# A change to a kernel

A Trainium2 kernel in Tile. Each change is traced through the code before it is run; then its result is given, and at the end why.

## The inputs

From the reference program:

~~~python
D_MODEL = 2048
BATCH = 1
SEQ = 256
DEPTH = 2
GRID_W = 64
N_BRANCH = 4
BRANCH_W = D_MODEL // N_BRANCH
SHORT_CONV = 3
HEAD_DIM = 64
N_Q_HEADS = BRANCH_W // HEAD_DIM
N_KV_HEADS = 2
KV_W = N_KV_HEADS * HEAD_DIM
Q_BLOCK = 128
ROPE_THETA = 10000.0
RWKV_N = 64
RWKV_H = BRANCH_W // RWKV_N
DECAY_LORA = 96
ICLR_LORA = 96
LONG_CONV = 31
RMS_EPS = 1e-6
GN_EPS = 64e-5
LN_EPS = 1e-5
SPLIT_SIZES = (
    BRANCH_W, BRANCH_W, BRANCH_W, BRANCH_W,
    BRANCH_W, KV_W, KV_W, BRANCH_W,
    BRANCH_W, BRANCH_W, BRANCH_W, BRANCH_W,
    BRANCH_W, BRANCH_W, BRANCH_W,
    N_BRANCH * D_MODEL,
)
P_IN = 13 * BRANCH_W + 2 * KV_W + N_BRANCH * D_MODEL
kernel_name = "bidir_parallel_hybrid_conv_gqa_rwkv7_conformer"
_first_inputs = setup_inputs
_narrow_inputs = setup_inputs
~~~

The reference program's inputs, by name, type and shape:

~~~text
x: float32 [1, 256, 2048]
norm_g: float32 [2, 2048]
w_in: float32 [2, 2048, 15104]
b_gate: float32 [2, 4, 2048]
conv_a_w: float32 [2, 3, 512]
q_norm_g: float32 [2, 64]
k_norm_g: float32 [2, 64]
w0: float32 [2, 2, 512]
w_lora_a: float32 [2, 2, 2048, 96]
w_lora_b: float32 [2, 2, 96, 512]
a0: float32 [2, 2, 512]
a_lora_a: float32 [2, 2, 2048, 96]
a_lora_b: float32 [2, 2, 96, 512]
mu_rkv: float32 [2, 2, 3, 512]
k_k: float32 [2, 512]
k_a: float32 [2, 512]
r_k: float32 [2, 8, 64]
gn_g: float32 [2, 512]
gn_b: float32 [2, 512]
dw_w: float32 [2, 31, 512]
dw_b: float32 [2, 512]
ln_g: float32 [2, 512]
ln_b: float32 [2, 512]
w_branch: float32 [2, 4, 512, 2048]
w_out: float32 [2, 2048, 2048]
final_norm_g: float32 [2048]
~~~

## The kernel

This version passes the check below. Parts that the changes do not touch are left out, as marked.

~~~python
import math
from contextlib import ExitStack, contextmanager
import numpy as np
import concourse.bass as bass
import concourse.tile as tile
from concourse import mybir
from concourse._compat import with_exitstack
F32 = mybir.dt.float32
F32R = mybir.dt.float32r
AF = mybir.ActivationFunctionType
ALU = mybir.AluOpType
AX = mybir.AxisListType
PSUM = bass.MemoryType.PSUM
DRAM = bass.MemoryType.DRAM
P = 128
D = 2048
S = 256
DEPTH = 2
W = 512
KT = D // P
NT = W // P
CH = 64
NCH = S // CH
LORA = 96
DECAY = math.exp(-0.5)
PAR = {}
# ... lines 27 to 32 left out
NPAR = _n
CST = {}
# ... lines 35 to 40 left out
NCST = _n
NKEEP = CST["bdones"]
C_A, C_B, C_C, C_D = 0, 2048, 2048 + 1280, 2048 + 1280 + 2048
C_G = 13 * W + 256
# ... lines 45 to 52 left out
    def hp(base, i):
        return [base + i * 64 + j for j in range(64)] + [base + (i + 4) * 64 + j for j in range(64)]
# ... lines 55 to 68 left out
TILES = tile_order()
SP, DVE, ACT = mybir.EngineType.SP, mybir.EngineType.DVE, mybir.EngineType.Activation
BR_ORDER = (0, 1, 3, 2)
def stream_order():
    t = lambda *names: [("B",) + x[:2] for n in names for x in TILES if x[0] in n]
    m = lambda br: [("M", br, g) for g in range(8)]
    return ([("L", j, 0) for j in range(3)] + t(("c_k", "c_r", "c_v"), ("k", "v"),
                                                ("q", "b_z", "a_cg", "a_x", "a_bg", "a_z"), ("d_gate", "d_val"))
            + [x for y in zip(m(0), m(1)) for x in y] + t(("d_z",)) + m(3) + t(("c_z",)) + m(2) + [("O", 0, g) for g in range(8)])
STREAM = stream_order()
NCHUNK = sum({"L": 2, "B": 2, "M": 5, "O": 4}[x[0]] for x in STREAM)
class Arena:
    U = 32
    RECENT = 6
    def __init__(self, ap, words):
        self.ap, self.n = ap, words // self.U
        self.when = np.zeros(self.n, np.int64)
        self.used = np.zeros(self.n, bool)
        self.live = {}
        self.tick = 0
        self.peak = 0
# ... lines 90 to 118 left out
    def free(self):
        return int((~self.used).sum()) * self.U
    def put(self, j, m):
        self.tick += 1
        self.used[j:j + m] = False
        self.when[j:j + m] = self.tick
class Side:
    def __init__(self, gen, at, lead):
        self.gen, self.at, self.lead, self.alive = gen, at, lead, True
        self.due = self.want = self.net = 0
        self.purse = self
class Engine:
    def __init__(self, k, name):
        self.k, self.name, self.real = k, name, getattr(k.tc.nc, name)
# ... lines 133 to 167 left out
    def __init__(self, k):
        for n in ("tensor", "vector", "scalar", "gpsimd", "sync"):
            setattr(self, n, Engine(k, n))
class Kern:
    AHEAD = 3
    FAR = 1
    INFL = 1.05
    RAW = 8
    BUSY = 1.2
    SLACK = 0.4
    LEAD = 1.7
    TWAIT = 24.0
    XSTEP = 1.0
    PARTS = 1
    LATE = 3.0
    LEAD_A = 2.0
    LEAD_B = 1.8
    LEAD_D = 1.0
    TAP = 1.0
    DMA = 2.5
    SLABS = 9
    ARENA = (32 + 474 + 32 + 8 - 8 + 16 - 64 + 128 + 16 + 6 - 88 - 16 - 8 - 16 - 32 * FAR - 32 * PARTS - 16) * 32
    def __init__(self, ctx, tc, io):
# ... lines 191 to 197 left out
        pool = lambda name, space=None: ctx.enter_context(
            tc.tile_pool(name=name, bufs=1, space=space) if space else tc.tile_pool(name=name, bufs=1))
        self.cst = pool("cst")
        self.wp = pool("wp")
# ... lines 202 to 207 left out
        self.arena = Arena(self.cst.tile([P, self.ARENA], F32, name="arena"), self.ARENA)
# ... lines 209 to 223 left out
        self.arena.live[id(ap)] = (ap, m, str(shape), j)
        return ap
    def room(self, words):
        e = self.cur
        e.want, e.net = 0, 0
        while self.arena.free() < words + 640 + sum(max(0, x.want - x.net) for x in self.side):
            yield 0.4
        e.want = words
    def f(self, *aps):
        for ap in aps:
            _, m, _, j = self.arena.live.pop(id(ap))
            self.arena.put(j, m)
            if self.cur:
                self.cur.purse.net -= m * Arena.U
    def slab(self, shape, dt=F32):
        self.n += 1
        return self.sp.tile(shape, dt, tag="slab", bufs=self.SLABS, name=f"slab_{self.n}")
    def scratch(self, shape):
        self.n += 1
        return self.dr.tile(shape, F32, name=f"scratch_{self.n}")
    def a1(self):
        return self.a([P, S])
    def psum(self, tag, bufs):
        self.n += 1
        return self.ps.tile([P, 512], F32, tag=tag, bufs=bufs, name=f"{tag}_{self.n}")
    def pside(self):
        self.ring = self.ring[1:] + [self.now + 1.5]
        return self.psum("sd", 4)
    def add(self, gen, lead=None):
        e = Side(gen, self.now, lead or self.LEAD)
        if self.cur:
            e.purse = self.cur.purse
        self.side.append(e)
        return e
    @contextmanager
    def rush(self):
        self.rushing = True
        with self.tc.high_priority():
            yield
        self.rushing = False
    def step(self, e):
        self.due = max(self.now, e.due)
        self.landed = 0.0
        self.cur = e
        c = next(e.gen, None)
        self.cur = None
        e.due = max(self.due, self.landed)
        if c is None:
            e.alive = False
            self.side.remove(e)
        else:
            e.at = self.now + c if c > 0 else e.due + self.SLACK
    def pump(self):
        for e in list(self.side):
            if e.at <= self.now and max(self.clk.values()) - self.now < e.lead and self.ring[-3] <= self.now:
                self.step(e)
    def drain(self, e):
        t = self.now
        e.lead = max(e.lead, self.LATE)
        while e.alive:
            if self.now > t + 300:
                raise RuntimeError(f"{e.gen.__name__} is stuck: {self.arena.free()} words free, "
                                   f"{[(x.gen.__name__, x.want, x.net, x.at) for x in self.side]}")
            self.now += 0.2
            self.pump()
    def consts(self):
        nc = self.nc
        self.c = self.cst.tile([P, NKEEP], F32, name="consts")
        k = lambda n, w: self.c[:, CST[n]:CST[n] + w]
        self.ident, self.ones = k("ident", P), k("ones", P)
        self.cos, self.sin = k("cos", S), k("sin", S)
        self.mlow, self.mup, self.scan, self.i64 = k("mlow", CH), k("mup", CH), k("scan", S), k("i64", CH)
        self.cen = k("cen", P)
        self.par = []
        for l in range(DEPTH):
            t = self.cst.tile([P, NPAR], F32, name=f"par{l}")
            self.par.append(t)
        e = self.cst.tile([P, 4], F32, name="eps")
        for i, v in enumerate((1e-6, 64e-5, 1e-5)):
            nc.gpsimd.memset(e[:, i:i + 1], v)
        self.e_rms, self.e_gn, self.e_ln = (e[:, i:i + 1] for i in range(3))
        def zeros(name, shape):
            t = self.cst.tile(shape, F32, name=name)
            nc.gpsimd.memset(t, 0.0)
            return t
        self.bd = {n: [zeros(f"bd{n}{i}", [P, *shape]) for i in range(m)] for n, m, shape in
                   (("T", 1, (NT * NCH, P)), ("X", 1, (NT * NCH, 32)), ("K", 1, (NCH, P)), ("E", 2, (4, 2, P)), ("M", 2, (2, P)), ("R", 2, (2, P)))}
        self.kz = zeros("kz", [P, 2, S])
        self.bdS = [zeros(f"bdS{i}", [P, P]) for i in range(4)]
        self.nS = 0
        self.rd = self.cst.tile([P, NT, NCH, CH], F32, name="rd")
    def pc(self, name, i=0):
        o = PAR[name] + i
        return self.par[self.l][:, o:o + 1]
    def stream(self):
        for l in range(DEPTH):
            for j in range(NCHUNK):
                yield self.io["w"][l, j]
    def wtile(self, tag, bufs, dt=F32):
        self.n += 1
        return self.wp.tile([P, 1024], dt, tag=tag, bufs=bufs, name=f"{tag}_{self.n}")
    def load(self):
        src = next(self.src, None)
        if src is None:
            return False
        raw = self.wtile("raw", 3 + self.FAR)
        with self.tc.high_priority():
            self.nc.sync.dma_start(raw, src)
        self.raws.append(raw)
        return True
    def fetch(self):
# ... lines 335 to 339 left out
        raw = self.raws.pop(0)
        hi = self.wtile("hi", 3, F32R)
        lo = self.wtile("lo", 2, F32R)
        with self.tc.high_priority():
            nc.scalar.activation(hi, raw, AF.Copy)
            nc.vector.tensor_tensor(lo, raw, hi.bitcast(F32), ALU.subtract)
        self.ready.append((hi, lo))
        return True
    def chunk(self):
        while len(self.ready) < self.AHEAD and self.fetch():
            pass
        return self.ready.pop(0)
    def passes(self, o, w, xs, first, last):
        nc = self.nc
        hi, lo = w
        for i, (c, x) in enumerate(xs):
            nc.tensor.matmul(o, hi[:, c * P:(c + 1) * P], x[:, 0, :], start=first and i == 0, stop=False)
            nc.tensor.matmul(o, hi[:, c * P:(c + 1) * P], x[:, 1, :], start=False, stop=False)
            self.pump()
        for i, (c, x) in enumerate(xs):
            nc.tensor.matmul(o, lo[:, c * P:(c + 1) * P], x[:, 0, :], start=False, stop=last and i == len(xs) - 1)
            self.pump()
    def wide(self, o, w, xs, first, last):
        nc = self.nc
        hi, lo = w
        for i, (c, x) in enumerate(xs):
            nc.tensor.matmul(o, hi[:, c * P:(c + 1) * P], x, start=first and i == 0, stop=False)
            self.pump()
        for i, (c, x) in enumerate(xs):
            nc.tensor.matmul(o[:, 0], lo[:, c * P:(c + 1) * P], x[:, 0, :], start=False, stop=last and i == len(xs) - 1)
            self.pump()
    def tile_b(self, src):
        self.tiles += 1
        o = self.psum(*(("mb", 1) if self.tiles == 4 else ("mg", 3))).rearrange("p (a t) -> p a t", a=2)
        for j in range(2):
            w = self.chunk()
            self.wide(o, w, [(k % 8, src[k // 4][:, k % 4]) for k in range(j * 8, j * 8 + 8)], j == 0, j == 1)
        return o
    def tile_branch(self, y):
        ps = self.psum("mb", 1)
        w = self.chunk()
        for j in range(2):
            self.passes(ps[:, j * S:(j + 1) * S], w, [(j * NT + k, y[:, k]) for k in range(NT)], True, True)
        return ps.rearrange("p (j t) -> p j t", j=2)
    def whole(self, out, ps):
        nc = self.nc
        with self.tc.high_priority():
            nc.scalar.activation(out, ps[:, 1], AF.Copy)
            nc.vector.tensor_tensor(out, ps[:, 0], out, ALU.add)
        return out
    def operand(self):
        return self.slab([P, 4, 2, S], F32R)
    def split(self, hi, lo, src, scale=1.0):
        nc = self.nc
        nc.scalar.activation(hi, src, AF.Copy, scale=scale)
        nc.vector.scalar_tensor_tensor(lo, src, scale, hi.bitcast(F32), ALU.mult, ALU.subtract)
    def new_rstd(self, sums):
        self.rbc = self.a([P, S], True)
        self.rsqrt(sums, 1.0 / D, self.e_rms, self.rbc)
    def first_x(self):
        nc = self.nc
        self.l = 0
        self.xT = [self.operand() for _ in range(4)]
        self.xs = [self.a([P, 4, S], True) for _ in range(4)]
        with self.tc.high_priority(), self.tc.manual_schedule(engines={SP, ACT, DVE}):
            nc.scalar.preload_act_table_set("natural_log")
            self.load()
            nc.sync.dma_start(self.par[0], self.io["par"][0])
            for g in range(4):
                nc.sync.dma_start(self.xs[g], self.io["xT"][:, 4 * g:4 * g + 4, :])
                if g == 1:
                    self.load()
            self.load()
            nc.sync.dma_start(self.c, self.io["cst"][:, :NKEEP])
            self.load()
            nc.sync.dma_start(self.par[1], self.io["par"][1])
            self.fetch()
            sq = None
            for g, xt in enumerate(self.xs):
                for j in range(4):
                    self.split(self.xT[g][:, j, 0, :], self.xT[g][:, j, 1, :], xt[:, j], self.pc("norm_g", 4 * g + j))
                if g == 1:
                    self.fetch()
            for g, xt in enumerate(self.xs):
                s = self.a([P, 4, S])
                nc.scalar.activation(s, xt, AF.Square)
                if g == 0:
                    sq = s
                    self.fetch()
                else:
                    nc.vector.tensor_tensor(sq, sq, s, ALU.add)
                    self.f(s)
            nc.vector.tensor_tensor(sq[:, 0:2], sq[:, 0:2], sq[:, 2:4], ALU.add)
            nc.vector.tensor_tensor(sq[:, 0], sq[:, 0], sq[:, 1], ALU.add)
            sums = self.pside()[:, :S]
            nc.tensor.matmul(sums, self.ones, sq[:, 0], start=True, stop=True)
            self.new_rstd(sums)
            self.f(sq)
# ... lines 438 to 453 left out
    def evac(self, out, ps):
        self.whole(out, ps)
        if self.raw:
            self.nc.vector.tensor_tensor(out, out, self.rbc, ALU.mult)
    def silu2(self, z):
        nc = self.nc
        s, y = self.a([P, S], True), self.a1()
        self.whole(y, z)
        nc.scalar.activation(s, y, AF.Tanh, scale=0.5)
        nc.vector.scalar_tensor_tensor(s, s, 1.0, y, ALU.add, ALU.mult)
        self.f(y)
        return s
    def finish(self, ys, i, y):
        self.split(ys[:, i, 0, :], ys[:, i, 1, :], y)
    def rsqrt(self, ps, scale, eps, out, made=None):
        nc = self.nc
        def after(i, prev, kind):
            self.tc.add_manual_dep(i.ins, prev.ins.name, mybir.DependencyInfo(kind, mybir.DependencyReason.DATA),
                                   reason="tables")
            return i
        sync, order = mybir.DependencyClass.Sync, mybir.DependencyClass.NoSync
        with self.tc.high_priority():
            if made:
                i = after(nc.scalar.preload_act_table_set("natural_log"), made, sync)
# ... lines 478 to 497 left out
    def parts(self, x):
        self.n += 1
        n = int(np.prod(x.shape[1:]))
        t = self.wp.tile([P, 2, 512], F32R, tag="part", bufs=self.PARTS, name=f"part_{self.n}")
        hi, lo = t[:, 0, :n], t[:, 1, :n]
        view = lambda a: a.rearrange("p (a t) -> p a t", a=x.shape[1]) if len(x.shape) > 2 else a
        self.nc.scalar.activation(view(hi), x, AF.Copy)
        self.nc.vector.tensor_tensor(view(lo), x, view(hi).bitcast(F32), ALU.subtract)
        return hi, lo
    def exact(self, ps, stationary, parts):
        hi, lo = parts
        self.nc.tensor.matmul(ps, stationary, hi, start=True, stop=False)
        return self.nc.tensor.matmul(ps, stationary, lo, start=False, stop=True)
    def head_rstd(self, x):
        nc = self.nc
        out = self.a1()
        nc.scalar.activation(out, x, AF.Square)
        parts = self.parts(out)
        yield 0
        ps = self.pside()[:, :S]
        self.rsqrt(ps, 1.0 / 64, self.e_rms, out, self.exact(ps, self.bdr, parts))
        yield 0
        return out
# ... lines 521 to 537 left out
        lo, hi = slice(0, 64), slice(64, 128)
# ... lines 539 to 602 left out
    def conv_d(self, acc, i, u):
        nc = self.nc
        w = lambda j: self.pc("dw_w", j * NT + i)
        a = acc[:, i]
        nc.vector.tensor_scalar(a, u[:, 0:S], w(0), self.dwb2[:, i:i + 1], ALU.mult, ALU.add)
        for j in range(1, 31):
            nc.vector.scalar_tensor_tensor(a, u[:, j:j + S], w(j), a, ALU.mult, ALU.add)
            yield self.TAP
        self.f(u)
# ... lines 612 to 655 left out
    def rwkv(self, rkv, tl, cz):
        nc = self.nc
        lo, hi = slice(0, 64), slice(64, 128)
# ... lines 659 to 661 left out
        for d in range(2):
# ... lines 663 to 815 left out
            for p in range(NT):
# ... lines 817 to 823 left out
                for half in range(2):
# ... lines 825 to 832 left out
                    def mm2(lhs, rhs, c0=0):
                        ps = self.pside()
                        for c in range(c0, 2):
                            a, b = cols[c]
                            self.blocks(ps[:, a:b], lhs(c), rhs[:, a:b], True, True)
                        return ps
                    j3 = self.a([P, w])
                    with self.rush():
                        nc.scalar.activation(j3, mm2(lambda c: bdt[:, 2 * half + c], qq[:, 0])[:, :w], AF.Copy)
                    yield 0
                    hs = self.a([P, 2, P])
                    c0 = int(first)
                    ps = mm2(lambda c: ex[:, 3, c], j3, c0)[:, :2 * P].rearrange("p (c n) -> p c n", c=2)
                    with self.rush():
                        nc.vector.tensor_tensor(hs[:, c0:, 0:CH], ps[:, c0:, 0:CH], rd[:, p, 2 * half + c0:2 * half + 2], ALU.add)
                        nc.vector.tensor_tensor(hs[:, c0, CH:], ps[:, c0, CH:], self.i64, ALU.add)
                    ls = self.a([P, w])
                    with self.rush():
                        nc.vector.tensor_tensor(ls, mm2(lambda c: mk[:, c], j3)[:, :w], qq[:, 1, :w], ALU.add)
                    self.f(j3)
                    yield 0
                    for c in range(2):
# ... lines 855 to 861 left out
                        if b - a == P:
                            bs = self.bdS[self.nS % 4]
                            self.nS += 1
                            with self.rush():
                                nc.scalar.activation(bs[lo, 0:CH], ps[lo, CH:P], AF.Copy)
                                nc.scalar.activation(bs[hi, CH:P], ps[hi, CH:P], AF.Copy)
                        nc.scalar.activation(y[:, t0:t0 + CH], ps[:, 0:CH], AF.Copy)
                        yield 0
                        if b - a == P:
                            ps = self.pside()
                            nc.tensor.transpose(ps[:, :P], bs, self.ident)
                            s0 = self.a([P, P])
                            with self.rush():
                                nc.scalar.activation(s0, ps[:, :P], AF.Copy, scale=dend[:, p, 2 * half + c:2 * half + c + 1])
                            yield 0
# ... lines 877 to 909 left out
    def blocks(self, o, w, x, start, stop):
        self.nc.tensor.matmul(o, w, x, start=start, stop=stop)
# ... lines 912 to 945 left out
        lo, hi = slice(0, 64), slice(64, 128)
# ... lines 947 to 970 left out
        nc.tensor.matmul(ps4[:, 2], vv[:, p, ts], self.cen, start=True, stop=True)
        nc.tensor.transpose(ps4[:, 3], al[:, p, ts], self.ident)
        for h, (dst, cols) in enumerate(((lo, slice(0, CH)), (hi, slice(CH, P)))):
            for j, src in enumerate((hi, lo)):
                nc.scalar.activation(ex[dst, j, :, CH:], ps4[src, 0:2, cols], AF.Copy)
            for c, src in enumerate((lo, hi)):
                nc.scalar.activation(ex[dst, 2:4, c, cols], ps4[src, 2:4, cols], AF.Copy)
            if h == 0:
                yield 0.6
        out.append((ex, mk, w))
        yield 0
    def layer(self, l):
        nc, io = self.nc, self.io
        self.l = l
        par = lambda n, w: self.par[l][:, PAR[n]:PAR[n] + w]
        self.n += 1
        dv = self.cst.tile([P, 24 + 8 + 8 + 4 + 4 + 4], F32, name=f"derived{l}")
        self.omu, self.w0h, self.a0h, self.kah, self.dwb2, self.gnb2 = (
            dv[:, a:b] for a, b in ((0, 24), (24, 32), (32, 40), (40, 44), (44, 48), (48, 52)))
        bg = self.cst.tile([P, 4 * KT], F32, name=f"b_gate{l}")
        nc.vector.tensor_scalar(bg, par("b_gate", 4 * KT), 0.5, None, ALU.mult)
        self.bgh, self.fng = bg, par("fng", KT)
        nc.vector.tensor_scalar(self.omu, par("mu", 24), -1.0, 1.0, ALU.mult, ALU.add)
        for o, n, w, f in ((self.w0h, "w0", 8, 0.5), (self.a0h, "a0", 8, 0.5), (self.kah, "k_a", 4, 0.5),
                           (self.dwb2, "dw_b", 4, 2.0), (self.gnb2, "gn_b", 4, 2.0)):
            nc.vector.tensor_scalar(o, par(n, w), f, None, ALU.mult)
        lt = [self.a([P, S], True) for _ in range(4)]
        tl = [[lt[0], lt[1]], [lt[3], lt[2]]]
        rkv = [self.a([P, NT, S + 2], True) for _ in range(3)]
        for u in rkv:
            nc.vector.memset(u[:, :, 0:1], 0.0)
            nc.vector.memset(u[:, :, S + 1:S + 2], 0.0)
        if l == 0:
            t = self.a([P, 2, P])
            nc.sync.dma_start(t, io["cst"][:, NKEEP:].rearrange("p (a n) -> p a n", a=2))
            rounded = self.cst.tile([P, 2, P], F32R, name="rounded")
            nc.scalar.activation(rounded, t, AF.Copy)
            self.f(t)
            self.bdr, self.permr = rounded[:, 0], rounded[:, 1]
        self.ys = [None] * 4
        self.merged = 0
        got = {}
        gens = [[] for _ in range(4)]
        acc = [None] * 8
        mT = []
        self.raw, self.hk = True, 0
        h = [self.operand() for _ in range(4)]
        norm = self.add(self.normalise(h))
        for n, (kind, a, i) in enumerate(STREAM):
            if n == self.RAW:
                self.drain(norm)
                self.f(self.rbc)
                self.raw, self.xT = False, h
            if kind == "L":
                ps = self.tile_b(self.xT)
                self.evac(lt[a], ps)
                nc.gpsimd.dma_start(lt[3][a * (P - LORA):(a + 1) * (P - LORA)], lt[a][LORA:])
                if a < 2:
                    nc.scalar.activation(lt[a][:LORA], lt[a][:LORA], AF.Tanh)
            elif kind == "B":
                self.tile_in(a, i, self.tile_b(self.xT), got, gens, rkv, tl)
            elif kind == "M":
                self.merge(l, a, i, acc, mT, gens[a])
                self.merged += i == 7
        self.project(l, mT)
    def tile_in(self, name, i, ps, got, gens, rkv, tl):
        nc = self.nc
        if name in ("c_r", "c_k", "c_v"):
            self.evac(rkv["rkv".index(name[2])][:, i, 1:S + 1], ps)
            if name == "c_v":
                self.cv = i
            if (name, i) == ("c_v", 1):
                self.cz = []
                gens[2].append(self.add(self.rwkv(rkv, tl, self.cz)))
        elif name in ("k", "v", "q", "a_cg", "a_bg"):
            got[name] = self.a([P, S], True)
            self.evac(got[name], ps)
            if name == "v":
                self.qz = []
                gens[1].append(self.add(self.branch_b(got.pop("k"), got.pop("v"), self.qz), self.LEAD_B))
        elif name == "b_z":
            self.qz.append((got.pop("q"), self.silu2(ps)))
        elif name == "a_x":
            u = got["a_u"] = self.a([P, S + 2], True)
            nc.vector.memset(u[:, 0:1], 0.0)
            nc.vector.memset(u[:, S + 1:S + 2], 0.0)
            x = self.whole(self.a1(), ps)
            nc.vector.tensor_tensor(u[:, 1:S + 1], got["a_cg"], x, ALU.mult)
            self.f(x)
            self.f(got.pop("a_cg"))
        elif name == "a_z":
            if i == 0:
                self.ys[0] = self.operand()
            gens[0].append(self.add(self.branch_a(self.ys[0], i, got.pop("a_u"), got.pop("a_bg"), self.silu2(ps)), self.LEAD_A))
        elif name == "d_gate":
            got[name] = self.a([P, S], True)
            self.whole(got[name], ps)
            nc.scalar.activation(got[name], got[name], AF.Tanh, scale=0.5)
        elif name == "d_val":
            if i == 0:
                self.dacc = self.a([P, NT, S], True)
                self.convs, self.dz = [], []
                gens[3].append(self.add(self.branch_d(self.dacc, self.convs, self.dz), self.LEAD_D))
            u = self.a([P, S + 30], True)
            nc.vector.memset(u[:, 0:15], 0.0)
            nc.vector.memset(u[:, S + 15:], 0.0)
            x = self.whole(self.a1(), ps)
            nc.vector.scalar_tensor_tensor(u[:, 15:S + 15], got["d_gate"], 1.0, x, ALU.add, ALU.mult)
            self.f(x, got.pop("d_gate"))
            self.convs.append(self.conv_d(self.dacc, i, u))
        elif name == "d_z":
            self.dz.append(self.silu2(ps))
        elif name == "c_z":
            self.cz.append(self.silu2(ps))
    def merge(self, l, br, g, acc, mT, gens):
        nc = self.nc
        first, last = br == BR_ORDER[0], br == BR_ORDER[-1]
        z = self.a([P, 2, S], True)
        for j in range(2):
            o = br * KT + 2 * g + j
            self.whole(z[:, j], self.tile_b(self.xT))
            nc.scalar.activation(z[:, j], z[:, j], AF.Tanh, scale=0.5, bias=self.bgh[:, o:o + 1])
        for e in gens:
            self.drain(e)
        psb = self.tile_branch(self.ys[br])
        if first:
            acc[g] = self.a([P, 2, S], True)
        with self.tc.high_priority():
            nc.vector.scalar_tensor_tensor(acc[g] if first else z, z, 1.0, psb, ALU.add, ALU.mult)
        if not first:
            nc.vector.tensor_tensor(acc[g], acc[g], z, ALU.add)
        self.f(z)
        if last:
            if g % 2 == 0:
                mT.append(self.operand())
            m, j = mT[-1], g % 2 * 2
            self.split(m[:, j:j + 2, 0, :], m[:, j:j + 2, 1, :], acc[g], 0.25)
            self.f(acc[g])
    def project(self, l, mT):
        nc, io = self.nc, self.io
        last = l == DEPTH - 1
        src = io["xT"] if l == 0 else self.x1
        if not last:
            self.x1 = self.dr.tile([P, KT, S], F32, name=f"x{l}")
            self.l = l + 1
        xT, xs, sq = [], [], None
        for g in range(8):
            kk = slice(2 * g, 2 * g + 2)
            xr = self.a([P, 2, S], True)
            nc.sync.dma_start(xr, src[:, kk])
            s = self.a([P, 2, S])
            if g < 7:
                for j in range(2):
                    ps = self.tile_b(mT)
                    for i in range(2):
                        nc.vector.tensor_tensor(xr[:, j], ps[:, i], xr[:, j], ALU.add)
                nc.scalar.activation(s, xr, AF.Square)
                if g == 0:
                    sq = s
                else:
                    nc.vector.tensor_tensor(sq, sq, s, ALU.add)
                    self.f(s)
            else:
                nc.vector.tensor_tensor(sq[:, 0], sq[:, 0], sq[:, 1], ALU.add)
                self.tc.keep_in_program_order(nc.scalar.preload_act_table_set("natural_log"))
                sums = self.pside()[:, :S]
                for j in range(2):
                    ps = self.tile_b(mT)
                    for i in range(2):
                        nc.vector.tensor_tensor(xr[:, j], ps[:, i], xr[:, j], ALU.add)
                    nc.scalar.activation(s[:, j], xr[:, j], AF.Square)
                    if j == 0:
                        nc.tensor.matmul(sums, self.ones, sq[:, 0], start=True, stop=False)
                for j in range(2):
                    nc.tensor.matmul(sums, self.ones, s[:, j], start=False, stop=j == 1)
                self.f(s)
            xs.append(xr)
            if last:
                for j in range(2):
                    nc.scalar.activation(xr[:, j], xr[:, j], AF.Copy, scale=self.fng[:, 2 * g + j:2 * g + j + 1])
                continue
            nc.sync.dma_start(self.x1[:, kk], xr)
            if g % 2 == 0:
                xT.append(self.operand())
            for j in range(2):
                k = 2 * g + j
                self.split(xT[-1][:, k % 4, 0, :], xT[-1][:, k % 4, 1, :], xr[:, j], self.pc("norm_g", k))
        self.new_rstd(sums)
        self.f(sq)
        self.xT, self.xs = xT, xs
        if not last:
            return
        for g in range(8):
            e = nc.gpsimd if g in (3, 6) else nc.vector
            e.tensor_tensor(xs[g], xs[g], self.rbc[:, None, :].to_broadcast([P, 2, S]), ALU.mult)
            (nc.sync if g % 2 else nc.scalar).dma_start(io["out"][:, 2 * g:2 * g + 2], xs[g])
    def run(self):
        self.src = self.stream()
        self.ready, self.raws = [], []
        self.tiles = 0
        self.consts()
        self.first_x()
        for l in range(DEPTH):
            self.layer(l)
@with_exitstack
def build(ctx: ExitStack, tc: tile.TileContext, io):
    Kern(ctx, tc, io).run()
def constants():
    c = np.zeros((P, NCST), np.float32)
    def put(name, a):
        c[:, CST[name]:CST[name] + a.shape[1]] = a
    i = np.arange(P)
    put("ident", np.eye(P))
    put("bdones", (i[:, None] // 64 == i[None, :] // 64) * 1.0)
    put("ones", np.ones((P, P)))
    perm = np.zeros((P, P))
    n = 16
    ang = np.zeros((P, S), np.float32)
    inv = (np.float32(10000.0) ** (-np.arange(n, dtype=np.float32) / np.float32(n))).astype(np.float32)
    t = np.arange(S)
    row, col = (t // 64).astype(np.float32), (t % 64).astype(np.float32)
    for m in range(P):
        b = m % 32
        if b < 16:
            perm[m + 16, m] = -1.0
        else:
            perm[m - 16, m] = 1.0
        ang[m] = (row if (m % 64) < 32 else col) * inv[b % 16]
    put("perm", perm)
    put("cos", np.cos(ang))
    put("sin", np.sin(ang))
    j = np.arange(CH)
    put("mlow", (j[None, :] < (i % 64)[:, None]) * 1.0)
    put("mup", ((i % 64)[:, None] <= j[None, :]) * 1.0)
    put("scan", np.broadcast_to((t % CH != 0) * 1.0, (P, S)))
    put("cen", np.eye(P) - (i[:, None] // 64 == i[None, :] // 64) / 64.0)
    put("i64", ((i % 64)[:, None] == j[None, :]) * 1.0)
    return c
def pack(inp):
    f = {k: np.asarray(v) for k, v in inp.items()}
    w_in = f["w_in"]
    par = np.empty((DEPTH, P, NPAR), np.float32)
    def put(l, name, a):
        a = a.reshape(-1, P)
        par[l, :, PAR[name]:PAR[name] + a.shape[0]] = a.T
    for l in range(DEPTH):
        put(l, "norm_g", f["norm_g"][l])
        put(l, "conv_a", f["conv_a_w"][l])
        put(l, "qg", np.concatenate([f["q_norm_g"][l]] * 2))
        put(l, "kg", np.concatenate([f["k_norm_g"][l]] * 2))
        put(l, "w0", f["w0"][l])
        put(l, "a0", f["a0"][l])
        put(l, "mu", f["mu_rkv"][l])
        for n in ("k_k", "k_a", "r_k", "gn_g", "gn_b", "dw_w", "dw_b", "ln_g", "ln_b"):
            put(l, n, f[n][l])
        put(l, "b_gate", f["b_gate"][l])
        put(l, "fng", f["final_norm_g"])
    w = np.empty((DEPTH, NCHUNK, P, 1024), np.float32)
    permb = np.concatenate([np.r_[i * 64:i * 64 + 64, (i + 4) * 64:(i + 4) * 64 + 64] for i in range(4)])
    colsof = {(n, i): c for n, i, c in TILES}
    def tiles(mat):
        n = mat.shape[1] // P
        return mat.reshape(2, 8, P, n, P).transpose(3, 0, 2, 1, 4).reshape(2 * n, P, 1024)
    for l in range(DEPTH):
        n = 0
        wl, al = f["w_lora_a"][l], f["a_lora_a"][l]
        R = P - LORA
        lora = [np.concatenate([m, al[0][:, j * R:(j + 1) * R]], 1) for j, m in enumerate((wl[0], wl[1], al[1]))]
        for kind, a, g in STREAM:
            c = slice(g * 256, (g + 1) * 256)
            if kind == "L":
                w[l, n:n + 2] = tiles(lora[a])
                n += 2
            elif kind == "B":
                w[l, n:n + 2] = tiles(w_in[l][:, colsof[a, g]])
                n += 2
            elif kind == "M":
                c0 = C_G + a * D + g * 256
                w[l, n:n + 4] = tiles(w_in[l][:, c0:c0 + 256])
                wb = f["w_branch"][l, a][:, c]
                wb = wb[permb] if a == 1 else wb
                w[l, n + 4] = wb.reshape(NT, P, 2, P).transpose(1, 2, 0, 3).reshape(P, 1024)
                n += 5
            else:
                w[l, n:n + 4] = tiles(f["w_out"][l][:, c])
                n += 4
        assert n == NCHUNK
    x = f["x"].reshape(S, D)
    lorab = np.stack([f["w_lora_b"], f["a_lora_b"]], 1).transpose(0, 2, 3, 1, 4)
    c = np.ascontiguousarray
    return {
        "xT": c(x.reshape(S, KT, P).transpose(2, 1, 0)),
        "cst": constants(),
        "par": par,
        "w": w,
        "lorab": c(lorab),
    }
def kernel(**inputs):
    import concourse.bacc as _bacc
    import concourse.tile as _tile
    from concourse.bass_utils import run_bass_kernel_spmd as _run
    nc = _bacc.Bacc("TRN2", target_bir_lowering=False, num_devices=1)
    arrays = pack(inputs)
    io = {k: nc.dram_tensor(k, v.shape, mybir.dt.from_np(v.dtype), kind="ExternalInput").ap() for k, v in arrays.items()}
    io["out"] = nc.dram_tensor("out_0_dram", (P, KT, S), F32, kind="ExternalOutput").ap()
    with _tile.TileContext(nc, schedule_with_timeline_sim=True) as tc:
        build(tc, io)
    r = _run(nc, [arrays], core_ids=[0])
    out = r.results[0]["out_0_dram"]
    return np.ascontiguousarray(out.transpose(2, 1, 0)).reshape(1, S, D)
~~~

## The check

Each version is built for the chip and then run in the instruction-level simulator with its race detector on. The run must end, and the outputs must be finite and agree with the reference within bounds. A version can fail by a data race, a semaphore race, a deadlock, NaN or inf, wrong values, a read of memory that it has not written, or a refusal by the build. The simulator fills memory that was never written with NaN and refuses most reads of bytes that still belong to an earlier tile. Tile gives a tile its slot at its first write; tiles of one tag take their slots in the order in which the code first writes them, while other ready work may be reordered; a deadlock over slots is found when the kernel is built.

## Change 1, to the kernel above

~~~diff
--- before.py
+++ after.py
@@ -1168,10 +1168,11 @@
         self.src = self.stream()
         self.ready, self.raws = [], []
         self.tiles = 0
-        self.consts()
-        self.first_x()
-        for l in range(DEPTH):
-            self.layer(l)
+        with self.tc.manual_schedule(engines={mybir.EngineType.PE}):
+            self.consts()
+            self.first_x()
+            for l in range(DEPTH):
+                self.layer(l)
 @with_exitstack
 def build(ctx: ExitStack, tc: tile.TileContext, io):
     Kern(ctx, tc, io).run()
~~~

### Trace

1. The single hunk is in `run`. It wraps `consts()`, `first_x()` and both `layer(l)` calls in `manual_schedule(engines={mybir.EngineType.PE})`. No buffer, bank, tag, shape or index changes. TensorE instructions now keep traced order. Inside it, `first_x` still opens `manual_schedule(engines={SP, ACT, DVE})`.

2. Names and operands. `mybir` is imported, and the code already uses `mybir.EngineType.SP`. Memory use is unchanged, so space is not in question. Every written value has the same writer and dtype as before. Tile still generates the data semaphores, so a race or stale read has no source in the hunk.

3. What can a fixed PE order break? Arena reuse follows traced accesses, so its edges point forward. Slot reuse can point backward: a tile's first write may wait for a reader traced later. Such an edge is harmless only while the later reader can run first. The rotating tags to examine are `hi` 3, `lo` 2, `raw` 4, `part` 1, `sd` 4, `mg` 3, `mb` 1 and `slab` 9.

4. `raw` in `first_x`. There are four `self.load()` calls against `3 + self.FAR` = 4 slots. Three fetches pop three of them. The interior of `fetch` is partly left out and may load more, but a later raw waits only for the ACT copy and DVE subtract of an earlier one. No PE reader is involved, so `raw` closes.

5. `hi` and `lo` in `first_x`. Fetch 1 is before the split loop, fetch 2 at `g == 1` of it, and fetch 3 at `g == 0` of the square loop. Each makes `hi = self.wtile("hi", 3, F32R)` and `lo = self.wtile("lo", 2, F32R)`. `hi` takes three slots of three. `lo` 1 and 2 fill both slots, so `lo` 3 needs `lo` 1 to be released.

6. Who releases `lo` 1? Its readers are the second loop of `wide`, `hi, lo = w` with `lo[:, c * P:(c + 1) * P]`. The first `chunk()` call is in `tile_b` for STREAM item `("L", 0, 0)`, inside `layer(0)`, after all of `first_x`. In `chunk()`, `ready` already has three entries, so chunk 1 is popped. Its eight `lo` matmuls are the release of `lo` 1.

7. DVE order in `first_x` is pinned. Fetch 3 emits `nc.vector.tensor_tensor(lo, raw, hi.bitcast(F32), ALU.subtract)` at `g == 0`. Behind it on DVE come `sq` adds for g = 1, 2, 3, then `sq[:, 0:2]` and `sq[:, 0]`. All wait behind the `lo` 3 subtract, hence behind chunk 1's `lo` matmuls.

8. How does the earlier version get through? Chunk 1's matmuls need `xT`, whose sixteen splits are traced before fetch 3 on both pinned engines, plus `hi` 1 and `lo` 1. They need nothing after fetch 3. With PE free, they run ahead of the `sums` matmul, `lo` 1 is released, DVE proceeds, and `sums` follows. They write tag `mg`, while `sums` writes `sd`, so no PSUM slot ties them.

9. With PE in traced order, `nc.tensor.matmul(sums, self.ones, sq[:, 0], start=True, stop=True)` precedes every `wide` matmul. It needs the last `sq[:, 0]` add. That add is behind the `lo` 3 subtract on DVE; the subtract needs `lo` 1 released; that needs chunk 1's matmuls; they are behind `sums` on PE. The cycle is closed: sums → DVE adds → `lo` 3 → chunk 1 → sums.

10. Does the nested context remove PE from the pinned set during `first_x`? If the inner set replaces the outer, `sums` would be unpinned and chunk 1 could pass it. The printed lines do not show which, and the Trainium skill does not say. Nesting that adds engines is the natural reading, and it gives the cycle on every schedule.

11. Remaining places. `part` has one slot, and `head_rstd` yields between `parts(out)` and `exact`. Another generator with a larger `lead` could trace its own `parts` and `exact` in between; PE would then meet the second `exact` first, and it would wait for the first. The unseen generators decide whether this happens, so it is only possible. In `project`, `sums` is first written after the j = 0 tile, with side generators drained, and closes. Steady-state `lo` use is fine: chunk n+2's subtract waits for chunk n's matmuls, while DVE is not pinned there.

12. Ranking: the `lo` cycle at the start of layer 0 comes first and is independent of timing, subject to step 10; the `part` inversion is second. The forecast is a deadlock over slots, found when the kernel is built.

Verdict before the run: it deadlocks (chance of passing: 14 in 100).

### Result

The version deadlocked.

~~~text
DeadlockException: Deadlock detected!
Tile raw_29_278 (needed by I-279, InstDMACopy from kernel.py::165) is waiting for a slot of tag 'raw' of pool 'wp' (bufs=4); all of that tag's slots are held by raw_22_228, raw_26_256, raw_7_124, raw_8_127.
Tile lo_14_172 (needed by I-174, InstTensorTensor from kernel.py::165) is waiting for a slot of tag 'lo' of pool 'wp' (bufs=2); all of that tag's slots are held by lo_10_131, lo_12_151.
Tile hi_23_230 (needed by I-232, InstActivation from kernel.py::165) is waiting for a slot of tag 'hi' of pool 'wp' (bufs=3); all of that tag's slots are held by hi_11_150, hi_13_171, hi_9_130.
If the tiles on a line above must be live at the same time, raise bufs= for their tag or give some of them another tag.
  line 1277, in kernel: with _tile.TileContext(nc, schedule_with_timeline_sim=True) as tc:
~~~

## Trying a fix

Step 9 already found this cycle: `lo_14_172` is the third fetch's tile, and `lo_10_131` with `lo_12_151` fill both `lo` slots. The `raw` and `hi` lines follow from it. The third `self.fetch()` must stand behind the pinned DVE adds that feed `sums`; moving it needs no extra buffer.

~~~diff
--- before.py
+++ after.py
@@ -426,5 +426,4 @@
                 if g == 0:
                     sq = s
-                    self.fetch()
                 else:
                     nc.vector.tensor_tensor(sq, sq, s, ALU.add)
@@ -436,4 +435,5 @@
             self.new_rstd(sums)
             self.f(sq)
+            self.fetch()
     def normalise(self, h):
         nc = self.nc
~~~

The adds into `sq` no longer wait for a `lo` slot, so `sums` runs, then the first chunk's matmuls free `lo_10_131`, and the moved subtract gets its slot. PE stays pinned and no space is added. The remaining risk is a second inversion that this fault hid: `part` has one slot, and `head_rstd` yields between `parts` and `exact`, while other users may lie in left-out lines. That makes passing a little better than even. Chance of passing: 56 in 100.

The patched version passed the check.

The run confirms that moving the third `self.fetch()` cures the fault for the check with PE still pinned throughout; the patched version was not run on a chip. It gives up that fetch's early place among the squares. "must stand behind" is too strong: a third `lo` slot would break the cycle too, at a cost in space. By the printed code the fetch could also stand just before the `sums` matmul, still behind the adds; neither alternative was run. The feared `part` inversion, partly a guess at left-out lines, did not occur.

## Why change 1 failed

The deciding rule is that a tile's first write must not wait for a slot whose releasing reader is pinned, on any engine, behind an instruction that depends on that write. It comes from the code and the message, which names the held slots but not the PE link. Before change 1, PE was free in `first_x`, so the first chunk's matmuls could go ahead of `sums`.

On a chip. The build stops while the instructions are being ordered, so no program exists and nothing reaches a chip.

The trace in hindsight. Step 9 decided the case, resting on steps 5 to 8, and these hold. Step 4 rightly finds no PE reader of `raw`; its line in the message is a consequence.

Step 10 rested on a guess about nested `manual_schedule`. The deadlock makes it likely that the outer pin held inside `first_x`. Step 11's possible `part` inversion rested on left-out generators. The patched version pins PE through `first_x` and both layers with the same single `part` slot and builds, so that inversion does not occur in it.

To carry over. When an engine is newly held to program order, list each tile first written before its tag's earlier tiles are read, and check whether the releasing reader is now queued behind an instruction that depends on that write, following the chain through the other pinned engines.
